# A change to a kernel

A Trainium2 kernel in raw Bass. Each change is traced through the code before it is run; then its result is given, and at the end why.

## The inputs

From the reference program:

~~~python
D_MODEL = 1024
BATCH = 1
SEQ = 1024
DEPTH = 1
PLE_DIM = 256
EXPAND = 2
D_MIX = EXPAND * D_MODEL
D_HGRN = D_MIX // 2
D_FOX = D_MIX - D_HGRN
HGRN_HEAD_DIM = 128
HGRN_HEADS = D_HGRN // HGRN_HEAD_DIM
FOX_HEAD_DIM = 64
FOX_HEADS = D_FOX // FOX_HEAD_DIM
HGRN_CHUNK = 32
FOX_BLOCK = 128
NORM_EPS = 1e-6
D_IN = 4 * D_HGRN + 4 * D_FOX + FOX_HEADS
SPLIT_POINTS = tuple(D_HGRN * j for j in range(1, 5)) + tuple(4 * D_HGRN + D_FOX * j for j in range(1, 5))
DEPTH_2 = 2
GRID_W = 64
CTX_LEN = 256
N_MIXERS = 2
HEAD_DIM = 64
N_HEADS = D_MODEL // HEAD_DIM
A_KV_HEADS = 4
A_GROUPS = N_HEADS // A_KV_HEADS
A_WINDOW = 128
A_BLOCK = 128
A_INNER = N_HEADS * HEAD_DIM
A_KV_DIM = A_KV_HEADS * HEAD_DIM
A_IN_DIM = 2 * A_INNER + 2 * A_KV_DIM
B_KH_MAX = 8
B_KW = 16
B_QW = 16
B_REG_W = 2 * B_KW
B_INNER = N_HEADS * HEAD_DIM
B_IN_DIM = 4 * B_INNER
ROPE_BASE = 10000.0
LN_EPS = 1e-5
NEG_INF = -1e30
DEEPNORM_ALPHA = (2.0 * DEPTH_2) ** 0.25
N_LAYERS_B = DEPTH_2 // 2
def setup_inputs(seed=0):
    out = dict(first_inputs(seed))
    for name, value in second_inputs(seed + 1).items():
        if name != "x":
            out[name + "_2"] = value
    return out
def setup_inputs(seed=0):
    import zlib
    import numpy as np
    out = dict(_drawn_inputs(seed))
    spreads = {}
    factors = {'b_ada_2': 8.0, 'a_sink_2': 45.56, 'b_rel_bias_2': 4.457, 'ctx_2': 2.828}
    for name, (base, spread) in spreads.items():
        noise = np.random.default_rng([zlib.crc32(name.encode()), seed]).standard_normal(out[name].shape)
        drawn = base * np.exp(spread * noise) if base else spread * noise
        out[name] = __import__('jax').numpy.asarray(drawn.astype(out[name].dtype))
    for name, factor in factors.items():
        out[name] = (out[name] * factor).astype(out[name].dtype)
    return out
~~~

## The kernel

This version passes the check below. Parts that the changes do not touch are left out, as marked.

~~~python
from contextlib import ExitStack
import numpy as np
import concourse.bass as bass
from concourse import mybir
F32 = mybir.dt.float32
F32R = mybir.dt.float32r
ALU = mybir.AluOpType
ACT = mybir.ActivationFunctionType
AX = mybir.AxisListType.X
ds = bass.ds
P = 128
T = 1024
D = 1024
C = 256
TC = T + C
KT = D // P
CH = 512
PLE = 256
HG = 8
PAIRS = 8
# ... lines 21 to 28 left out
ADA_UNITS = 48
# ... lines 30 to 33 left out
U_FOX = U_FZ + 2
U_OUT = U_FOX + 4 * PAIRS
U_PLE = U_OUT + 2 * KT
U_GATE = U_PLE + 2
# ... lines 38 to 43 left out
def build_program(nc, a):
    ctx = ExitStack()
    def sb(name, shape, dt=F32, at=None):
        return (at or ctx).enter_context(nc.sbuf_tensor(name, shape, dt))
    def sem(name):
        return ctx.enter_context(nc.semaphore(name))
    with ctx:
        ps = ctx.enter_context(nc.psum_tensor("ps", [P, 8 * CH], F32))
        def bank(b, n=1):
            return ps[:, b * CH:(b + n) * CH]
        h_dram = nc.dram_tensor("residual", [KT, P, TC], F32).ap()
        y_dram = nc.dram_tensor("y_parts", [2, 17, P, TC], F32).ap()
# ... lines 56 to 58 left out
        ada = sb("ada", [P, ADA_UNITS, 2])
# ... lines 60 to 76 left out
        w_used = sem("w_used")
# ... lines 78 to 109 left out
        def project(pe, n, slot, hi, lo, chunks, done, tiles=range(KT), first=0, start=True, stop=True, last=True,
                    ready=None, tiles_outer=False, late=None):
            pe.wait_ge(w_ready, n + 1)
            steps = [(c, i) for c in range(len(chunks)) for i in range(len(tiles))]
            if tiles_outer:
                steps.sort(key=lambda s: s[1])
            for c, i in steps:
                cols, out, waits = chunks[c]
                if i == 0:
                    for s, v in waits:
                        pe.wait_ge(s, v)
                if ready and (c == 0):
                    pe.wait_ge(*ready(i))
                if late and c == 1 and i == len(tiles) - 1:
                    pe.wait_ge(*late)
                for p, (w, u) in enumerate(((whi, hi), (whi, lo), (wlo, hi))):
                    mm = pe.matmul(out, w(slot, tiles[i]), u[:, first + i, cols],
                                   start=start and i == 0 and p == 0,
                                   stop=stop and i == len(tiles) - 1 and p == 2)
                if i == len(tiles) - 1:
                    mm.then_inc(w_used if last and c == len(chunks) - 1 else done, 1)
# ... lines 131 to 139 left out
        def split_unit(pool, s):
# ... lines 141 to 143 left out
            pool.tensor_tensor(w_lo[:, s, :], raw[:, s, :], w_hi[:, s, :].bitcast(F32),
                               ALU.subtract).then_inc(w_ready, 1)
        def stream_splits(pool):
# ... lines 147 to 150 left out
            with pool.Fori(1, UNITS // 2) as i:
                for s in range(2):
                    pool.wait_ge(raw_loaded[s], i * 16 + 16)
                    pool.wait_ge(w_used, i * 2 + (s - 1))
# ... lines 155 to 164 left out
        def norm1_act(act):
# ... lines 166 to 173 left out
            for k in range(KT):
                act.wait_ge(n1_scaled, k + 1)
                nc.scalar.copy(u_hi[:, k, :], x_sb[:, k, :]).then_inc(n1_hi, 1)
# ... lines 177 to 182 left out
        def norm1_dve(dve):
# ... lines 184 to 191 left out
            def low(k):
                dve.wait_ge(n1_hi, k + 1)
                dve.tensor_tensor(u_lo[:, k, :], x_sb[:, k, :], u_hi[:, k, :].bitcast(F32),
                                  ALU.subtract).then_inc(u_ready, 1)
            for k in range(KT):
                dve.scalar_tensor_tensor(x_sb[:, k, :], x_sb[:, k, :], vecs[:, V_NORM + k:V_NORM + k + 1],
                                         bank(6, 2), ALU.mult, ALU.mult).then_inc(n1_scaled, 1)
# ... lines 199 to 259 left out
        def hgrn_pe(pe):
# ... lines 261 to 266 left out
            with pe.Fori(0, HG) as h:
                n = h * 4 + U_HGRN
                def unit(j, b, waits):
                    project(pe, n + j, j % 2, u_hi, u_lo,
                            [(slice(c * CH, c * CH + CH), bank(b + c), waits if c == 0 else []) for c in range(2)],
                            h_chunk, ready=(lambda k: (u_ready, k + 1)) if j == 0 else None)
# ... lines 273 to 282 left out
                for what in (h_k, h_q, h_sg):
                    pe.wait_ge(what, h + 1)
# ... lines 285 to 317 left out
        def hgrn_act(act):
# ... lines 319 to 323 left out
            def high_part(h):
                act.wait_ge(h_yt, h + 1)
                act.wait_ge(h_spill, h * 32)
                nc.scalar.copy(yh_hi[:], o_n[:]).then_inc(h_hi, 1)
# ... lines 328 to 333 left out
            with act.Fori(0, HG) as h:
                act.wait_ge(h_chunk, h * 4 + 1)
                act.wait_ge(w_used, h * 4 + 1)
# ... lines 337 to 354 left out
                act.wait_ge(w_used, h * 4 + 2)
                nc.scalar.activation(q_t[:], bank(2, 2), ACT.Copy, scale=float(P) ** -0.5).then_inc(h_q, 1)
                spill(h)
                act.wait_ge(h_chunk, h * 4 + 3)
                act.wait_ge(w_used, h * 4 + 3)
                nc.scalar.copy(i_t[:], bank(4, 2)).then_inc(h_it, 1)
                act.wait_ge(h_chunk, h * 4 + 4)
                act.wait_ge(w_used, h * 4 + 4)
                nc.scalar.activation(silu_h[:], bank(0, 2), ACT.Silu).then_inc(h_sg, 1)
                act.wait_ge(h_tr, h * 2 + 1)
                nc.scalar.copy(i_tok[:].rearrange("p j t -> p (j t)"), bank(6, 2)).then_inc(h_tok, 1)
                act.wait_ge(h_tr, h * 2 + 2)
                nc.scalar.copy(k_tok[:].rearrange("p j t -> p (j t)"), bank(6, 2)).then_inc(h_tok, 1)
# ... lines 368 to 376 left out
        def hgrn_dve(dve):
# ... lines 378 to 382 left out
            dve.tensor_tensor(lnom[:], lb_in, lb_in, ALU.subtract).then_inc(lb_set, 1)
# ... lines 384 to 396 left out
            def low_part(h):
                dve.wait_ge(h_hi, h + 1)
                dve.tensor_tensor(yh_lo[:], o_n[:], yh_hi[:].bitcast(F32), ALU.subtract).then_inc(h_lo, 1)
            with dve.Fori(0, HG) as h:
# ... lines 401 to 411 left out
                dve.tensor_scalar(t_a[:], t_a[:], head_vec[:, 1:2], None, ALU.add).then_inc(h_t2, 1)
# ... lines 413 to 425 left out
                for lv in range(LEVELS):
# ... lines 427 to 431 left out
                    dve.tensor_tensor(e[:, :, 1, :], b[:, :, 1, :], mid, ALU.subtract).then_inc(h_e, 1)
                bt = b128[:].rearrange("p (j t) -> p j t", t=P)
                dve.tensor_tensor(k_out[:].rearrange("p (j t) -> p j t", t=P),
                                  bt[:, :, P - 1:P].broadcast_to([P, 8, P]), bt, ALU.subtract).then_inc(h_e, 2)
# ... lines 436 to 464 left out
                for lv in range(LEVELS):
# ... lines 466 to 473 left out
                    add = ps[:, 6 * CH + lv * P:6 * CH + (lv + 1) * P]
                    if lv == 0:
                        dve.wait_ge(h_ds, h + 1)
                        dve.tensor_copy(states[:, 0, :], add).then_inc(h_s, 1)
                    else:
                        dve.scalar_tensor_tensor(states[:, lv, :], states[:, lv - 1, :], tile_decay[:, lv:lv + 1],
                                                 add, ALU.mult, ALU.add).then_inc(h_s, 1)
# ... lines 481 to 488 left out
        class Attention:
# ... lines 490 to 516 left out
            def plan(self, ahead):
# ... lines 518 to 520 left out
                def add(group, eng, cost):
# ... lines 522 to 689 left out
            def free(self, b):
# ... lines 691 to 693 left out
            def finish_act(self, act, it, y_index, cols):
                act.wait_ge(self.copied["dve"], (it + 1) * self.copies["dve"])
                act.wait_ge(self.spilled, it * 32)
                nc.scalar.copy(self.y_hi[:], self.y[:]).then_inc(self.hi_done, 1)
# ... lines 698 to 701 left out
            def finish_dve(self, dve, it):
                dve.wait_ge(self.hi_done, it + 1)
                dve.tensor_tensor(self.y_lo[:], self.y[:], self.y_hi[:].bitcast(F32),
                                  ALU.subtract).then_inc(self.lo_done, 1)
        def rows_of(hd):
            return slice(hd * HD, hd * HD + HD)
        class Flow:
            LEAD = ("V",)
            def __init__(self, name, segments, shared, by_parts, follows=None, banks=(0, 2, 4, 6)):
# ... lines 711 to 713 left out
                def signal(what):
                    return sem(f"flow_{what}")
# ... lines 716 to 794 left out
            def plan(self, before, turns, final, tables, last_fill):
# ... lines 796 to 798 left out
                FULL = 3 * KT
# ... lines 800 to 826 left out
                ready = self.chunks[-1]["out"]
                for it, units in enumerate(turns):
# ... lines 829 to 842 left out
                    def fill_to(n):
                        n = min(n, FULL * len(fill))
                        while at["fill"] < n:
                            part = min(n - at["fill"], FULL - at["fill"] % FULL)
# ... lines 847 to 946 left out
                    ready = self.chunks[-1]["out"]
            def free(self, b):
                return [[(self.shifted, self.count["S"]), (self.freed, self.count["G"]), (self.left, self.count["seg"]),
                         self.chunks[-1 if (self.chunks[-1]["seq"] - b) % 2 == 0 else -2]["out"]][b // 2]]
            def projections(self, pe, hi, lo, ready, before):
                for ch in self.chunks:
# ... lines 953 to 960 left out
                    for k in range(KT):
                        if ready and ch["seq"] == 0:
                            pe.wait_ge(*ready(k))
                        for p, (w, u) in enumerate(((whi, hi), (whi, lo), (wlo, hi))):
                            mm = pe.matmul(ps[:, b:b + ch["n"]], w(slot, k), u[:, k, ch["c0"]:ch["c0"] + ch["n"]],
                                           start=k == 0 and p == 0, stop=k == KT - 1 and p == 2)
                            if k == KT - 1 and p == 2:
                                mm.then_inc(w_used if ch["last"] else self.chunk, 1)
# ... lines 969 to 972 left out
            def pe(self, pe, steps, flow, before):
                for step in steps:
# ... lines 975 to 977 left out
                    elif step[0] == "S":
                        s = step[1]
                        pe.wait_ge(self.shifted, s["n"] - 1)
                        if s["head"]:
                            pe.wait_ge(*s["ready"])
# ... lines 983 to 996 left out
                    elif step[0] == "T":
# ... lines 998 to 1006 left out
                        elif g["kind"] == "P":
                            pe.wait_ge(self.exped, g["exped"])
                            for j, (hd, qi, l0) in enumerate(g["items"]):
# ... lines 1010 to 1018 left out
                    elif step[0] == "V":
# ... lines 1020 to 1025 left out
                        for j, (p0, n, vb, hd, o0) in enumerate(g["adds"]):
                            for part, pt in enumerate((self.pt_hi, self.pt_lo)):
                                mm = pe.matmul(ps[:, o + o0:o + o0 + n], self.v[:, vb, kv if self.shared else hd, :],
                                               pt[:, g["high"] % 2, p0:p0 + n],
                                               start=g["starts"] and j == 0 and part == 0,
                                               stop=g["ends"] and j == len(g["adds"]) - 1 and part == 1)
# ... lines 1032 to 1035 left out
            def act(self, act, steps, evacuate, load):
                for step in steps:
# ... lines 1038 to 1044 left out
                    elif step[0] == "T" and step[1]["kind"] != "N":
# ... lines 1046 to 1048 left out
                        if g["kind"] == "P":
                            w = P * len(g["items"])
                            nc.scalar.copy(self.pt_hi[:, g["high"] % 2, 0:w], ps[:, t:t + w]).then_inc(self.high, 1)
                        else:
                            b0, n = g["chunk"]["c0"] // P, g["chunk"]["n"]
                            nc.scalar.copy(self.v[:, b0:b0 + n // P, :, 0:HD],
                                           ps[:, t:t + n].rearrange("p (j h d) -> p j h d", h=2, d=HD)
                                           ).then_inc(self.high, 1)
                    elif step[0] == "E":
                        act.wait_ge(*step[1]["done"])
                        evacuate(act, step[1])
                    elif step[0] == "M":
# ... lines 1061 to 1064 left out
                        nc.scalar.copy(self.o_other[0:HD, :], ps[HD:P, o:o + 2 * P])
                        nc.scalar.copy(self.o_other[HD:P, :], ps[0:HD, o + 2 * P:o + CH]).then_inc(self.moved, 1)
                    elif step[0] == "W":
                        act.drain()
                        nc.scalar.activation(self.silu[:], self.silu[:], ACT.Silu).then_inc(self.gated, 1)
                    elif step[0] == "Y":
                        _, it, cols = step
                        act.wait_ge(self.gathered, self.y_parts(it, cols))
                        act.wait_ge(self.spilled, 32 * (self.turns0 + it))
                        nc.scalar.copy(self.y_hi[:, cols], self.y[:, cols]).then_inc(self.hi_done, 1)
                    elif step[0] == "D":
                        self.spill(act, step[1], step[2])
                    elif step[0] == "L":
                        load(act, step[1], step[2])
            def spill(self, act, it, cols):
                act.wait_ge(self.lo_done, self.y_parts(it, cols))
                done = self.spilled_early if cols in self.early else self.spilled
                for part, src in ((0, self.y_hi[:].bitcast(F32)), (1, self.y[:])):
                    act.dma_start(y_dram[part, self.y_index(it), :, cols], src[:, cols]).then_inc(done, 16)
            def y_parts(self, it, cols):
# ... lines 1085 to 1088 left out
            def dve(self, dve, steps, start, masks, evacuate, load):
                for step in steps:
                    if step[0] == "S":
# ... lines 1092 to 1098 left out
                        for i in range(len(rows[0])):
# ... lines 1100 to 1102 left out
                            for hd in range(2):
# ... lines 1104 to 1107 left out
                                ins = dve.tensor_tensor_reduce(
                                    self.l_of(s["seg"], s["qi"], hd)[:, l0:l0 + n], ps[:, o:o + n], mask, -1.0,
                                    start(s["it"], hd) if first else self.nm[:, u, k:k + 1], ALU.add, ALU.min,
                                    self.nm[:, u, 0:1] if end else self.nm[:, u, k + 1:k + 2])
                        ins.then_inc(self.shifted, 1)
                    elif step[0] == "T":
                        g = step[1]
                        t = (self.t_bank + g["n"] % 2) * CH
                        if g["kind"] == "P":
                            dve.wait_ge(self.high, g["high"])
                            w, i = P * len(g["items"]), g["high"] % 2
                            dve.tensor_tensor(self.pt_lo[:, i, 0:w], ps[:, t:t + w], self.pt_hi[:, i, 0:w].bitcast(F32),
                                              ALU.subtract).then_inc(self.freed, 1)
                        elif g["kind"] == "VT":
                            dve.wait_ge(self.high, g["high"])
                            b0, n = g["chunk"]["c0"] // P, g["chunk"]["n"]
                            dve.tensor_tensor(self.v[:, b0:b0 + n // P, :, HD:P],
                                              ps[:, t:t + n].rearrange("p (j h d) -> p j h d", h=2, d=HD),
                                              self.v[:, b0:b0 + n // P, :, 0:HD].bitcast(F32),
                                              ALU.subtract).then_inc(self.freed, 1)
# ... lines 1128 to 1132 left out
                    elif step[0] == "I":
# ... lines 1134 to 1140 left out
                    elif step[0] == "O":
# ... lines 1142 to 1146 left out
                        dve.tensor_tensor(y[0:HD], ps[0:HD, o:o + 2 * P], self.o_other[0:HD, :], ALU.add)
                        dve.tensor_tensor(y[HD:P], ps[HD:P, o + 2 * P:o + CH], self.o_other[HD:P, :],
                                          ALU.add).then_inc(self.left, 1)
                    elif step[0] == "E":
                        evacuate(dve, step[1])
                    elif step[0] == "Y":
# ... lines 1153 to 1157 left out
                    elif step[0] == "D":
                        _, it, cols = step
                        y = self.y[:, cols]
                        dve.wait_ge(self.hi_done, self.y_parts(it, cols))
                        dve.tensor_tensor(y, y, self.y_hi[:, cols].bitcast(F32),
                                          ALU.subtract).then_inc(self.lo_done, 1)
                    elif step[0] == "B":
# ... lines 1165 to 1178 left out
        fox.y_first = 1 + HG
# ... lines 1180 to 1198 left out
        def fz_pe(pe):
            pe.wait_ge(h_sc, 8 * HG)
            project(pe, U_FZ, 0, u_hi, u_lo, [(slice(c * CH, c * CH + CH), bank(2 + c), []) for c in range(2)], h_chunk)
            pe.wait_ge(w_ready, U_FZ + 2)
            pe.drain().then_inc(w_used, 1)
        def fz_act_part(act):
            act.wait_ge(h_spill, 32 * (HG + 1))
            act.dma_start(fb[:], a["fox_fb"]).then_inc(fb_loaded, 16)
            act.wait_ge(h_chunk, 4 * HG + 1)
            act.wait_ge(w_used, U_FZ + 1)
# ... lines 1209 to 1220 left out
        def fz_dve(dve):
            dve.wait_ge(h_spill, 32 * (HG + 1))
# ... lines 1223 to 1226 left out
            dve.scalar_tensor_tensor(nf_t[r], nf_t[r], 0.0, nf[r], ALU.min, ALU.subtract)
            dve.drain()
            dve.tensor_tensor_scan(nf[r], nf_b[r, 0, :], nf_t[r], 0.0, ALU.mult, ALU.subtract)
# ... lines 1230 to 1235 left out
        def fox_pe(pe):
            def before(ch):
                return [(h_yt, HG + 1)] if ch["seq"] == 0 else []
# ... lines 1239 to 1242 left out
        def fox_act(act):
            def evacuate(act, ch):
# ... lines 1245 to 1248 left out
                elif ch["kind"] == "K":
                    act.wait_ge(fox.scored, ch["scored"])
                    nc.scalar.copy(fox.k_hi[0][:, cols], src).then_inc(fox.high_out, 1)
                elif ch["kind"] == "V":
                    nc.scalar.copy(fox.vt[:, cols], src).then_inc(fox.act_out, 1)
                else:
                    nc.scalar.copy(fox.silu[:, cols], src).then_inc(fox.act_out, 1)
# ... lines 1256 to 1269 left out
        def fox_dve(dve):
            def evacuate(dve, ch):
                src, cols = fox.projected(ch), slice(ch["c0"], ch["c0"] + ch["n"])
                if ch["kind"] == "Q":
                    dve.wait_ge(fox.high_out, ch["out"][1])
                    dve.scalar_tensor_tensor(fox.q_lo[:, cols], src, HD ** -0.5, fox.q_hi[:, cols].bitcast(F32),
                                             ALU.mult, ALU.subtract).then_inc(fox.dve_out, 1)
                elif ch["kind"] == "K":
                    dve.wait_ge(fox.high_out, ch["out"][1])
                    dve.tensor_tensor(fox.k_lo[0][:, cols], src, fox.k_hi[0][:, cols].bitcast(F32),
                                      ALU.subtract).then_inc(fox.dve_out, 1)
            def load(dve, it, hd):
# ... lines 1282 to 1284 left out
                dve.tensor_tensor(nf_tri[:, hd, :].rearrange("p (b t) -> p b t", t=P),
                                  nf_b[:, hd, :].rearrange("p (b t) -> p b t", t=P),
                                  consts[:, K_TRI:K_TRI + P].unsqueeze(1).broadcast_to([P, 8, P]), ALU.add)
                dve.drain()
            def masks(it, s, hd):
                w, l0 = s["blk"]["width"], s["blk"]["pieces"][s["piece"]]["l0"]
                full, end = min(w - P, l0 + CH), min(w, l0 + CH)
                return (([(l0, full - l0, nf_b[:, hd, l0:full])] if full > l0 else [])
                        + ([(full, P, nf_tri[:, hd, full:end])] if end > full else []))
            dve.memset(fox_top[:], 3e38)
            fox.dve(dve, fox.lead, None, masks, evacuate, load)
            for hd in range(2):
                load(dve, 0, hd)
            for steps in fox.turns:
                fox.dve(dve, steps, lambda it, hd: fox_top[:], masks, evacuate, load)
        block1.close()
        ph4 = ctx.enter_context(ExitStack())
        y_parts = [(sb(f"y_hi{i}", [P, KT, T], F32R, ph4), sb(f"y_lo{i}", [P, KT, T], F32R, ph4)) for i in range(2)]
        h_area = ctx.enter_context(ExitStack())
        h_sb = sb("h_sb", [P, KT, T], at=h_area)
        x_in = sb("x_in", [P, 2, T], at=h_area)
        ctx_in = sb("ctx_in", [P, KT, C], at=h_area)
        assert 2 * T == KT * C
        p_in = ctx_in[:].rearrange("p k t -> p (k t)")
        cond = h_sb[:, 4:6, :]
# ... lines 1310 to 1318 stand in the diff
        x4_loaded = sem("x4_loaded")
        o_chunk = sem("o_chunk")
        o_added = sem("o_added")
        ph4b = ctx.enter_context(ExitStack())
        r_hi = sb("r_hi", [P, KT, T], F32R, ph4b)
        r_lo = sb("r_lo", [P, KT, T], F32R, ph4b)
        ple = sb("ple", [P, KT, T], at=ph4b)
        p_hi = sb("p_hi", [P, 2, T], F32R, ph4b)
        p_lo = sb("p_lo", [P, 2, T], F32R, ph4b)
        sig = sb("sig", [P, 1, T], at=ph4b)
        sq4 = sb("sq4", [P, T], at=ph4b)
        acc4 = sb("acc4", [P, T], at=ph4b)
        ph4b.close()
        p_loaded = sem("p_loaded")
        p_hi_set = sem("p_hi_set")
        p_lo_set = sem("p_lo_set")
        h_hi_set = sem("h_hi_set")
        h_lo_set = sem("h_lo_set")
        ple_chunk = sem("ple_chunk")
        ple_done = sem("ple_done")
        g_chunk = sem("g_chunk")
        g_sig = sem("g_sig")
        g_added = sem("g_added")
        def two_chunks(b, waits):
            return [(slice(c * CH, c * CH + CH), bank(b + c), waits if c == 0 else []) for c in range(2)]
        def modulation(dve, l):
            units = slice(24 * l, 24 * l + 24)
            ln_b = vecs[:, V_LNB:V_LNB + KT].unsqueeze(2).broadcast_to([P, KT, 2])
            dve.tensor_tensor(adv[:, units], ada[:, units], vecs[:, V_BADA:V_BADA + ADA_UNITS][:, units].unsqueeze(2)
                              .broadcast_to([P, 24, 2]), ALU.add)
            if l == 0:
                dve.memset(gates[:, 0, :, 2], 0.0)
            else:
                dve.tensor_scalar(gates[:, 1, :, 2], vecs[:, V_LNB:V_LNB + KT], ALPHA, None, ALU.mult)
            dve.drain()
            dve.tensor_scalar(mod_g[:, l], adv[:, 24 * l + 8:24 * l + 16, :], 1.0, None, ALU.add)
            dve.tensor_copy(gates[:, l, :, 0:2], adv[:, 24 * l + 16:24 * l + 24, :])
            dve.drain()
            if l == 0:
                dve.tensor_copy(mod_shift[:, 0], adv[:, 0:8, :])
                dve.tensor_tensor(mod_g[:, 0, :, 0], mod_g[:, 0, :, 0], vecs[:, V_FINAL:V_FINAL + KT], ALU.mult)
            else:
                dve.tensor_tensor(mod_shift[:, 1], mod_g[:, 1], ln_b, ALU.mult)
                dve.drain()
                dve.tensor_tensor(mod_shift[:, 1], mod_shift[:, 1], adv[:, 24:32, :], ALU.add)
                dve.tensor_tensor(mod_g[:, 1], mod_g[:, 1], vecs[:, V_LNG:V_LNG + KT].unsqueeze(2)
                                  .broadcast_to([P, KT, 2]), ALU.mult)
            dve.drain()
        def load_hgrn_parts(sp):
            sp.wait_ge(w_used, U_OUT)
            sp.wait_ge(h_spill, 32 * (HG + 1))
            for k in range(KT):
                for part in range(2):
                    sp.dma_start(y_parts[0][part][:, k, :].bitcast(F32), y_dram[part, 1 + k, :, 0:T]
                                 ).then_inc(y4_loaded[0], 16)
        def out1_pe(pe):
            with pe.Fori(0, 2) as i:
                for r in range(2):
                    pe.wait_ge(y4_loaded[r], 16 * 16)
                    for m in range(4):
                        free = [(o_added, i * (m + 1))] + fox.free(2 * m) + fox.free(2 * m + 1)
                        project(pe, i * 8 + (U_OUT + 4 * r + m), m % 2, *y_parts[r],
                                two_chunks(2 * m, [] if r else free), o_chunk, start=r == 0, stop=r == 1)
# ... lines 1382 to 1422 stand in the diff
                    ins.then_inc(ada_done, 1)
                    if (n + 1) % 12 == 0:
                        dve.drain()
# ... lines 1426 to 1441 stand in the diff
            pe.wait_ge(h_lo_set, KT)
            pe.wait_ge(ple_done, KT)
            with pe.Fori(0, KT // 2) as i:
                for m in range(2):
                    free = [(g_sig, i * 2 + (m - 1))] if m else [(g_sig, i * 2)]
                    project(pe, i * 2 + (U_GATE + m), m, r_hi, r_lo, two_chunks(2 * m, free), g_chunk)
# ... lines 1448 to 1457 stand in the diff
            act.dma_start(ctx_in[:], a["ctx_t"]).then_inc(ctx_loaded, 16)
            for m in range(KT):
                act.wait_ge(ple_chunk, 2 * (m + 1) - (m + 1) // 4)
                act.wait_ge(w_used, U_PLE + (m + 1) // 4)
                nc.scalar.copy(ple[:, m, :], bank(2 * (m % 2), 2)).then_inc(ple_done, 1)
            with act.Fori(0, KT // 2) as i:
                for m in range(2):
                    act.wait_ge(g_chunk, i * 2 + (m + 1))
                    act.wait_ge(w_used, i * 2 + (U_GATE + m + 1))
                    nc.scalar.activation(sig[:, 0, :], bank(2 * m, 2), ACT.Sigmoid).then_inc(g_sig, 1)
                    act.wait_ge(g_added, i * 2 + (m + 1))
                    act.wait_ge(n4_acc, i * 2 + m)
# ... lines 1470 to 1478 stand in the diff
                                  ALU.subtract).then_inc(h_lo_set, 1)
            dve.wait_ge(ple_done, KT)
            dve.memset(acc4[:], 0.0)
            with dve.Fori(0, KT // 2) as i:
                for m in range(2):
                    dve.wait_ge(g_sig, i * 2 + (m + 1))
                    row = lambda t: t[:, ds(i * 2 + m, 1), :].rearrange("p a t -> p (a t)")
                    dve.tensor_tensor(sig[:, 0, :], sig[:, 0, :], row(ple), ALU.mult)
                    dve.drain()
                    dve.tensor_tensor(row(h_sb), row(h_sb), sig[:, 0, :], ALU.add).then_inc(g_added, 1)
                    dve.wait_ge(n4_sq, i * 2 + (m + 1))
                    dve.tensor_tensor(acc4[:], acc4[:], sq4[:], ALU.add).then_inc(n4_acc, 1)
        ph4c = ctx.enter_context(ExitStack())
        diag4 = sb("diag4", [P, T], at=ph4c)
        ph4c.close()
        n4_sq = sem("n4_sq")
        n4_acc = sem("n4_acc")
        n4_mean = sem("n4_mean")
        n4_h = sem("n4_h")
        h_stored = sem("h_stored")
        ctx_loaded = sem("ctx_loaded")
        def norm4_act(act):
            act.wait_ge(n4_mean, 1)
            standard_deviations(act, T, 4, small[:, 1:2])
        def store_h3(act):
            for k in range(KT):
                act.wait_ge(n4_h, k + 1)
                act.dma_start(h_dram[k, :, 0:T], h_sb[:, k, :]).then_inc(h_stored, 16)
            act.wait_ge(ctx_loaded, 16)
            act.dma_start(h_dram[:, :, T:TC].rearrange("k p t -> p k t"), ctx_in[:]).then_inc(h_stored, 16)
# ... lines 1509 to 1515 left out
        def scale_h3(dve):
            for k in range(KT):
                dve.scalar_tensor_tensor(h_sb[:, k, :], h_sb[:, k, :], vecs[:, V_FINAL + k:V_FINAL + k + 1],
                                         bank(6, 2), ALU.mult, ALU.mult).then_inc(n4_h, 1)
        class Layer:
            def __init__(self, l, name, n_out, cols, first=None, by_parts=False):
# ... lines 1522 to 1539 left out
                for what in () if first else ("y_first", "y_early", "y_last", "res_loaded", "chunk", "gated", "added", "summed",
                                              "mean_sum", "centred", "sq_set", "sq_sum", "normed"):
                    self.sems[what] = sem(f"layer_{what}")
# ... lines 1543 to 1554 left out
            def load_parts(self, sp, mixer):
                sp.wait_ge(w_used, self.n_out)
                def load(k, cols, done):
                    for part, dst in ((0, self.yh), (1, self.yl)):
                        sp.dma_start(dst[:, k, cols].bitcast(F32), y_dram[part, k, :, cols]).then_inc(done, 16)
# ... lines 1560 to 1568 left out
            def pe(self, pe, mixer):
                last = (self.y_last, 32 * (self.l + 1))
                def ready(k):
                    return (self.y_first, 32 * (KT - 1) * (self.l + 1)) if k < KT - 1 else (
                        (self.y_early, 32 * len(mixer.early)) if self.by_parts else last)
                with pe.Fori(0, KT // 2) as i:
                    for m in range(2):
                        free = [w for b in (range(3) if m == 0 else range(3, 8)) for w in mixer.free(b)]
                        project(pe, i * 2 + (self.n_out + m), m, self.yh, self.yl,
                                self.span(3 * m, free + [(self.gated, i * 2 + (self.base + max(m - 1, 0)))]), self.chunk,
                                ready=ready, tiles_outer=m == 0 and not self.by_parts,
# ... lines 1580 to 1605 left out
            def dve(self, dve):
                l = self.l
                dve.memset(self.acc[:], 0.0)
                for k in range(KT):
# ... lines 1610 to 1612 left out
                    dve.wait_ge(w_used, self.n_out + k + 1)
                    ins = dve.tensor_scalar(self.tmp[:, 0, 0:T], ps[:, 3 * m * CH:3 * m * CH + T],
                                            gate[:, 0:1], gate[:, 2:3], ALU.mult, ALU.add)
# ... lines 1616 to 1621 left out
                    dve.scalar_tensor_tensor(self.h[:, k, :], self.res[:, m, :], ALPHA, self.tmp[:, 0, :],
                                             ALU.mult, ALU.add).then_inc(self.added, 1)
                    dve.drain()
                    dve.tensor_tensor(self.acc[:], self.acc[:], self.h[:, k, :], ALU.add).then_inc(self.summed, 1)
                dve.wait_ge(self.mean_sum, l + 1)
                for k in range(KT):
                    dve.tensor_tensor(self.h[:, k, :], self.h[:, k, :], self.flat(3), ALU.subtract
# ... lines 1629 to 1636 left out
        class Modulated:
# ... lines 1638 to 1649 left out
            def ready(self, k):
# ... lines 1651 to 1653 left out
            def part(self, i):
                return (slice(0, T), slice(T, TC))[i]
            def act(self, act, i):
                for k in range(KT):
# ... lines 1658 to 1660 left out
                    nc.scalar.activation(self.hi[:, k, self.part(i)], self.u[:, s % 2, 0:n], ACT.Identity,
                                         bias=mod_shift[:, self.l, k, i:i + 1]).then_inc(self.hi_set, 1)
            def dve(self, dve, i):
                n = (T, C)[i]
                def low(k):
                    s = i * KT + k
                    dve.wait_ge(self.hi_set, self.base + s + 1)
                    dve.scalar_tensor_tensor(self.lo[:, k, self.part(i)], self.u[:, s % 2, 0:n],
                                             mod_shift[:, self.l, k, i:i + 1], self.hi[:, k, self.part(i)].bitcast(F32),
                                             ALU.add, ALU.subtract).then_inc(self.lo_set, 1)
# ... lines 1671 to 1682 left out
        mod_a = Modulated(0, "wa", x_in, lambda k, i: ctx_in[:, k, :] if i else h_sb[:, k, :],
                          lambda i: None if i else bank(6, 2))
# ... lines 1685 to 1715 left out
        def wa_pe(pe):
            with pe.Fori(0, 2) as j:
                def unit(i, b, waits):
                    project(pe, j * 10 + (U_A + i), i % 2, mod_a.hi, mod_a.lo,
                            layer_a.span(b, waits, [mod_a.ctx_ready()]), wa.chunk, ready=mod_a.ready)
# ... lines 1721 to 1737 left out
        def wa_act(act):
            with act.Fori(0, 2) as j:
                def copied(i, b, scale=1.0, to=wa.y[:]):
                    act.wait_ge(wa.chunk, j * 20 + 2 * (i + 1))
                    act.wait_ge(w_used, j * 10 + (U_A + i + 1))
# ... lines 1743 to 1749 left out
                nc.scalar.copy(wa_v[:], ps[:, 0:TC].rearrange("p (j t) -> p j t", t=P)).then_inc(a_vc, 1)
                act.wait_ge(a_turned, j * 5 + 1)
                for kk in range(2):
                    for half in range(2):
                        ins = nc.scalar.copy(wa_k2a[kk][rows_of(half), :], wa.y[rows_of(kk), :])
                ins.then_inc(a_hi, 1)
                act.wait_ge(a_lo, j * 5 + 1)
                for g in range(4):
# ... lines 1758 to 1760 left out
                    for hd in range(2):
                        ins = nc.scalar.copy(wa.q2[hd][rows_of(hd), :], wa.y[rows_of(hd), :])
                    ins.then_inc(a_hi, 1)
                    act.wait_ge(wa.chunk, j * 20 + 2 * (4 + 2 * g))
                    act.wait_ge(w_used, j * 10 + (U_A + 4 + 2 * g))
# ... lines 1766 to 1768 left out
        def wa_dve(dve):
# ... lines 1770 to 1772 left out
            with dve.Fori(0, 2) as j:
                def rotate(i, n, it):
# ... lines 1775 to 1783 left out
                    dve.tensor_tensor(wa.y[:, 0:T], wa.y[:, 0:T], wa_shuf, ALU.add).then_inc(a_turned, 1)
                rotate(1, j * 8, j * 4)
                dve.wait_ge(a_hi, j * 5 + 1)
                for kk in range(2):
                    r = rows_of(kk)
                    for half in range(2):
                        ins = dve.tensor_tensor(wa_k2b[kk][rows_of(half), :], wa.y[r, :],
                                                wa_k2a[kk][r, :].bitcast(F32), ALU.subtract)
# ... lines 1792 to 1855 left out
        def nb_act(act):
            def evacuate(act, ch):
# ... lines 1858 to 1861 left out
                elif ch["kind"] == "K":
                    act.wait_ge(nb.scored, ch["scored"])
                    nc.scalar.copy(nb.k_hi[0][:, cols], src).then_inc(nb.high_out, 1)
                elif ch["kind"] == "V":
                    nc.scalar.copy(nb.vt[:, cols], src).then_inc(nb.act_out, 1)
                else:
                    nc.scalar.copy(nb.silu[:, cols], src).then_inc(nb.act_out, 1)
# ... lines 1869 to 1879 left out
        def nb_dve(dve):
            def evacuate(dve, ch):
                src, cols = nb.projected(ch), slice(ch["c0"], ch["c0"] + ch["n"])
                if ch["kind"] == "Q":
                    dve.wait_ge(nb.high_out, ch["out"][1])
                    dve.scalar_tensor_tensor(nb.q_lo[:, cols], src, HD ** -0.5, nb.q_hi[:, cols].bitcast(F32),
                                             ALU.mult, ALU.subtract).then_inc(nb.dve_out, 1)
                elif ch["kind"] == "K":
                    dve.wait_ge(nb.high_out, ch["out"][1])
                    dve.tensor_tensor(nb.k_lo[0][:, cols], src, nb.k_hi[0][:, cols].bitcast(F32),
                                      ALU.subtract).then_inc(nb.dve_out, 1)
# ... lines 1891 to 1934 left out
        def _(sp):
            for i in range(4):
                sp.dma_start(x_sb[:, 2 * i:2 * i + 2, :], a["x_t"][:, 2 * i:2 * i + 2, :]).then_inc(x_loaded[i], 16)
# ... lines 1938 to 1986 left out
        def _(dve):
# ... lines 1988 to 1995 left out
            dve.wait_ge(ctx_loaded, 16)
# ... lines 1997 to 2067 left out
    for part in range(4):
# ... lines 2069 to 2103 left out
~~~

## The check

Each version is built for the chip and then run in the instruction-level simulator with its race detector on. The run must end, and the outputs must be finite and agree with the reference within bounds. A version can fail by a data race, a semaphore race, a deadlock, NaN or inf, wrong values, a read of memory that it has not written, or a refusal by the build. The simulator fills memory that was never written with NaN and refuses most reads of bytes that still belong to an earlier tile.

## Change 1, to the kernel above

~~~diff
--- before.py
+++ after.py
@@ -1310,9 +1310,11 @@
         ada_pairs = [h_sb[:, 6:8, :], p_in.rearrange("p (u n) -> p u n", u=2)]
         PAIRS_ADA = ADA_UNITS // 2
         OUT1_ORDER = [("pair", p) for p in range(PAIRS_ADA)]
-        for k in range(4):
-            OUT1_ORDER.insert(10 + 3 * k, ("add", k))
+        for k, pairs_before in enumerate((9, 10, 12, 13)):
+            OUT1_ORDER.insert(pairs_before + k, ("add", k))
         OUT1_ORDER += [("add", k) for k in range(4, KT)]
+        def x_slot(k):
+            return k % 2 if k > 4 else 0
         h_area.close()
         ph4.close()
         y4_loaded = [sem("y4_loaded_hgrn"), sem("y4_loaded_fox")]
@@ -1382,41 +1384,53 @@
         def out1_act(act):
             for s, v in fox.quiet():
                 act.wait_ge(s, v)
-            for k in range(KT):
-                for part in range(2):
-                    act.dma_start(y_parts[1][part][:, k, :].bitcast(F32), y_dram[part, 1 + HG + k, :, 0:T]
-                                  ).then_inc(y4_loaded[1], 16)
             for i in range(2):
                 act.dma_start(cond[:, i, :], a["cond"][i:i + 1, :].broadcast_to([P, D])).then_inc(cond_loaded, 16)
             def load_pair(p):
                 act.dma_start(ada_pairs[p % 2], a["w_ada"][2 * p:2 * p + 2].rearrange("u p n -> p u n")
                               ).then_inc(ada_loaded[p % 2], 16)
             def load_x(k):
-                act.dma_start(x_in[:, 0, :], a["x_t"][:, k, :]).then_inc(x4_loaded, 16)
+                act.dma_start(x_in[:, x_slot(k), :], a["x_t"][:, k, :]).then_inc(x4_loaded, 16)
             load_pair(0)
             load_pair(1)
-            load_x(0)
             act.wait_ge(cond_loaded, 32)
             nc.scalar.activation(cond.rearrange("p a t -> p (a t)"), cond.rearrange("p a t -> p (a t)"),
                                  ACT.Silu).then_inc(cond_set, 1)
+            for k in range(KT):
+                for part in range(2):
+                    act.dma_start(y_parts[1][part][:, k, :].bitcast(F32), y_dram[part, 1 + HG + k, :, 0:T]
+                                  ).then_inc(y4_loaded[1], 16)
+            load_x(0)
             for what, n in OUT1_ORDER:
                 if what == "pair" and n + 2 < PAIRS_ADA:
                     act.wait_ge(ada_done, n + 1)
                     load_pair(n + 2)
-                elif what == "add" and n + 1 < KT:
-                    act.wait_ge(o_added, n + 1)
-                    load_x(n + 1)
                 elif what == "pair" and n == PAIRS_ADA - 1:
                     act.wait_ge(ada_done, PAIRS_ADA)
+                    load_x(5)
                     act.dma_start(p_in, a["p_t"].rearrange("p s t -> p (s t)")).then_inc(p_loaded, 16)
+                elif what == "add" and n < 4 or n == 4:
+                    act.wait_ge(o_added, n + 1)
+                    load_x(n + 1 if n < 4 else 6)
+                elif what == "add" and n == 5:
+                    act.wait_ge(o_added, 6)
+                    load_x(7)
+            act.wait_ge(p_loaded, 16)
+            nc.scalar.copy(p_hi[:].rearrange("p s t -> p (s t)"), p_in).then_inc(p_hi_set, 1)
+        def low_embeddings(dve):
+            dve.wait_ge(p_hi_set, 1)
+            dve.tensor_tensor(p_lo[:].rearrange("p s t -> p (s t)"), p_in,
+                              p_hi[:].bitcast(F32).rearrange("p s t -> p (s t)"), ALU.subtract).then_inc(p_lo_set, 1)
         def out1_dve(dve):
+            dve.memset(ada[:, ADA_UNITS - KT:, 1], 0.0)
             dve.wait_ge(cond_set, 1)
             for what, n in OUT1_ORDER:
                 if what == "pair":
                     dve.wait_ge(ada_loaded[n % 2], 16 * (n // 2 + 1))
                     for j in range(2):
                         w = ada_pairs[n % 2][:, j, :]
-                        for i, out in ((0, x_in[:, 1, :]), (1, w)):
+                        outs = ((0, x_in[:, 1, :]), (1, w))
+                        for i, out in outs if 2 * n + j < ADA_UNITS - KT else outs[:1]:
                             dve.drain()
                             ins = dve.tensor_tensor_reduce(out, w, cond[:, i, :], 1.0, small[:, 0:1], ALU.mult, ALU.add,
                                                            ada[:, 2 * n + j, i:i + 1])
@@ -1426,16 +1440,18 @@
                         modulation(dve, n // 12)
                 else:
                     i, m = n // 4, n % 4
+                    if n == KT - 1:
+                        low_embeddings(dve)
                     dve.wait_ge(x4_loaded, 16 * (n + 1))
                     dve.wait_ge(o_chunk, 8 * i + 4 + m + 1)
                     dve.wait_ge(w_used, 8 * i + U_OUT + 4 + m + 1)
-                    dve.tensor_tensor(h_sb[:, n, :], bank(2 * m, 2), x_in[:, 0, :], ALU.add).then_inc(o_added, 1)
+                    dve.tensor_tensor(h_sb[:, n, :], bank(2 * m, 2), x_in[:, x_slot(n), :], ALU.add).then_inc(o_added, 1)
         def ple_pe(pe):
             pe.wait_ge(p_lo_set, 1)
             for half in range(2):
                 for m in range(4):
                     j = 4 * half + m
-                    free = [(ple_done, j - 1)] if j >= 2 else [(o_added, KT)]
+                    free = [(ple_done, j - 1)] if j >= 2 else [(o_added, 5 + j)]
                     project(pe, U_PLE + half, half, p_hi, p_lo, two_chunks(2 * (m % 2), free), ple_chunk,
                             tiles=(2 * m, 2 * m + 1), last=m == 3)
         def gate_pe(pe):
@@ -1448,10 +1464,6 @@
         def ple_act(act):
             act.wait_ge(w_used, U_OUT + 12)
             for k in range(KT):
-                if k == KT - 1:
-                    act.wait_ge(o_added, KT)
-                    act.wait_ge(p_loaded, 16)
-                    nc.scalar.copy(p_hi[:].rearrange("p s t -> p (s t)"), p_in).then_inc(p_hi_set, 1)
                 act.wait_ge(o_added, k + 1)
                 nc.scalar.copy(r_hi[:, k, :], h_sb[:, k, :]).then_inc(h_hi_set, 1)
             act.wait_ge(p_lo_set, 1)
@@ -1470,9 +1482,6 @@
                     nc.scalar.activation(sq4[:], h_sb[:, ds(i * 2 + m, 1), :].rearrange("p a t -> p (a t)"),
                                          ACT.Square).then_inc(n4_sq, 1)
         def ple_dve(dve):
-            dve.wait_ge(p_hi_set, 1)
-            dve.tensor_tensor(p_lo[:].rearrange("p s t -> p (s t)"), p_in,
-                              p_hi[:].bitcast(F32).rearrange("p s t -> p (s t)"), ALU.subtract).then_inc(p_lo_set, 1)
             for k in range(KT):
                 dve.wait_ge(h_hi_set, k + 1)
                 dve.tensor_tensor(r_lo[:, k, :], h_sb[:, k, :], r_hi[:, k, :].bitcast(F32),
~~~

### Trace

1. The hunks, in order.
 - `OUT1_ORDER` and `x_slot`: add 0..3 now follow 9, 10, 12 and 13 pairs, and x tiles alternate over `x_in` slots 0 and 1 from k = 5.
 - `out1_act`: the y loads and `load_x(0)` move after the Silu; `load_x(5)`, `(6)` and `(7)` are issued at new points on `x4_loaded`; the `p_hi` copy moves here.
 - `low_embeddings`: takes the `p_lo` subtraction.
 - `out1_dve`: memsets `ada` units 40..47, column 1, and skips the i = 1 reduction there; calls `low_embeddings` before add 7; reads `x_in[:, x_slot(n), :]`.
 - `ple_pe`: waits `(o_added, 5 + j)` for j = 0, 1.
 - `ple_act` and `ple_dve`: lose the `p_hi` and `p_lo` blocks, with their waits on `o_added` KT, `p_loaded` and `p_hi_set`.

2. The order. There are 24 pairs. Insertion at 9, 11, 14, 16 gives pairs 0..8, add 0, pair 9, add 1, pairs 10 and 11, add 2, pair 12, add 3, pairs 13..23, adds 4..7. Does ACT stall before a pair DVE needs? Item pair n waits `ada_done` n + 1 and loads n + 2. Before add 3, item pair 12 has loaded 14 and item 11 has loaded 13. DVE reaches add 3 after pair 12, so `o_added` 4 arrives once PE finishes unit m = 3. PE for i = 0 needs only the y loads, `fox.free` and the split weights (`w_ready`). No cycle shows.

3. The ACT branches. Pair 22 falls past the first test (24 is not below 24) and matches none of the others. `what == "add" and n < 4 or n == 4` could match pair 4, but pair 4 takes the first branch. Adds 0..3 issue x1..x4, pair 23 issues x5, add 4 issues x6, add 5 issues x7. Each tile is loaded once.

4. Slot bytes. x5 goes to slot 1, which the reductions use as scratch; ACT first waits `ada_done` PAIRS_ADA = 24, so that scratch is finished. x6 into slot 0 waits `o_added` 5, after add 4 read slot 0. x7 into slot 1 waits `o_added` 6, after add 5 read slot 1. Buffer reuse closes.

5. Are the counts on `x4_loaded` still sound? DVE waits `dve.wait_ge(x4_loaded, 16 * (n + 1))`. Formerly x(n+1) was issued only after `o_added` n + 1, hence after DVE had seen x(n) fully landed, so one DMA was in flight on that semaphore.
 Now x4 is issued after `o_added` 4, when the count is 64. ACT goes on through pairs 13..23, waiting only on `ada_done`, which rests on the separate `ada_loaded` semaphores. Then it issues `load_x(5)`. DVE has not waited for 80 at that point: add 4 follows pair 23. Nothing establishes that x4 finished before x5 was issued.
 Add 4 waits for 80 = 64 + 16. Increments of x5 can supply part of that 16. The Trainium skill's DMA page says completion is not FIFO per issuing engine, and warns that two DMAs in flight sharing a semaphore can let the lower wait pass before the earlier one has landed. Being on one ACT queue is no remedy.

6. Does the same happen later? x6 is issued after `o_added` 5, when only 80 has been waited for, so x5 may still be in flight: the wait for 96 can be met by increments of x5 and x6. x7 is issued after `o_added` 6 (96 seen), with x6 possibly in flight: the wait for 112 is ambiguous too. The wait for 128 in add 7 is a full total. Three waits, 80, 96 and 112, can be met by different increments. The printed code elsewhere separates such loads (`x_loaded[i]`, `raw_loaded[s]`, `ada_loaded[p % 2]`) or waits for the whole total (`y4_loaded`, 256).

7. The moved `p_hi` copy. `h_area` and `ph4` close before `ph4b` opens, so with stack reuse `r_hi`, `r_lo` and `ple` (32 KiB each) lie on `y_hi0`, `y_lo0` and `y_hi1`. `p_hi` then begins at 96 KiB, on `y_lo1` k = 0, 1; `p_lo` lies on k = 2, 3. The whole of `ph4b` is 96 + 16 + 12 = 124 KiB, below `h_sb` at 128 KiB.
 Who still reads `y_lo1`? PE units i = 1, r = 1, m = 0..3, numbered U_OUT + 12..15. The copy now follows `act.wait_ge(o_added, 6)` and `act.wait_ge(p_loaded, 16)`. Add 5 waited `w_used` 8 + U_OUT + 4 + 1 + 1 = U_OUT + 14, so units through U_OUT + 13 are done. Units 14 and 15 read all eight tiles of `y_lo1` and nothing orders them before the copy. The removed `act.wait_ge(o_added, KT)` did. This is a second fault, a data race.
 `p_lo`, written after add 6, is similarly unordered with unit 15.

8. The removed `ple_dve` block. `low_embeddings` waits `p_hi_set` before add 7. ACT's copy needs `o_added` 6 and `p_loaded`, neither dependent on add 7, so there is no deadlock. `p_in` is loaded after `ada_done` 24, so its earlier pair data are finished with.

9. `ple_pe`. Banks 0 and 1 were last read by add 4 (`o_added` 5), banks 2 and 3 by add 5 (`o_added` 6). `5 + j` matches, and `p_lo_set` comes later anyway. Closed.

10. The `ada` memset. Units 40..47, column 1, feed `gates[:, 1, :, 1]`, the second layer's context gate. The memset precedes `modulation(dve, 1)` with drains between, so the bytes are written. The printed gate use takes `gate[:, 0:1]` and `gate[:, 2:3]`; a context use for layer 1 would stand in left-out lines. `ins` remains the last reduction of each pair, after a drain, so `ada_done` is still sound.

11. The moved y loads. PE waits `y4_loaded[r]` for 256, all sixteen DMAs, and `fox.quiet()` still precedes them. Cond and pair loads coming first only delays them. Closed.

12. Weighing. Two faults follow from printed lines. The x4/x5 overlap on `x4_loaded` is met first, at add 4's wait for 80. The `p_hi` write over `y_lo1` comes after add 5. Both are missing orderings on every build, although actual timing may hide wrong data. The forecast is a semaphore race on `x4_loaded`, with the data race on `y_lo1` as the alternative should the detector accept DMA increments of one queue as ordered.

Verdict before the run: it fails with a semaphore race (chance of passing: 5 in 100).

### Result

The version failed with a semaphore race.

~~~text
SemaphoreRace: DVE (I-20641) waits for semaphore $181 x4_loaded >= 96, which can be met by Activation (I-1509) (incremented it to 96) and also by Activation (I-1512) (incremented it to 112): on hardware the wait may pass after either.
~~~

## Trying a fix

Step 6 found it: DVE's wait for 96 is add 5's, I-1509 is x5 and I-1512 x6. One wait in `load_x` serves every tile, including step 5's 80 and step 6's 112. Step 7's race is mended too: the copy needs `w_used` U_OUT + 16.

~~~diff
--- before.py
+++ after.py
@@ -1391,4 +1391,6 @@
                               ).then_inc(ada_loaded[p % 2], 16)
             def load_x(k):
+                if k:
+                    act.wait_ge(x4_loaded, 16 * k)
                 act.dma_start(x_in[:, x_slot(k), :], a["x_t"][:, k, :]).then_inc(x4_loaded, 16)
             load_pair(0)
@@ -1417,4 +1419,5 @@
                     load_x(7)
             act.wait_ge(p_loaded, 16)
+            act.wait_ge(w_used, U_OUT + 16)
             nc.scalar.copy(p_hi[:].rearrange("p s t -> p (s t)"), p_in).then_inc(p_hi_set, 1)
         def low_embeddings(dve):
~~~

Each x tile is now issued after the previous one's full count, so every uncounted increment follows the counted ones. The `p_hi` copy now follows PE units U_OUT + 14 and 15, and `p_lo` follows through `p_hi_set`. Those units need no add after `o_added` 4, so waiting before add 7 closes no cycle. No semaphore is added. What remains is a fault in left-out lines, such as a layer 1 context gate use, which seems unlikely. Chance of passing: 88 in 100.

The patched version passed the check.

The run confirms that ordering each load behind the previous total removes the race; the patched version was not run on a chip. The patch cures that fault and keeps the new order, but x6 can no longer overlap x5, nor x7 overlap x6. The new wait supplies a missing order only before x6 and x7. x1 to x4 already followed `o_added`, and x5 already followed x4 through the pair loads, as shown below, so step 5's 80 needed no mending. The `w_used` wait was not run alone, so it is not proven. The forecast's remark on layer 1's context gate guessed at left-out lines.

## Why change 1 failed

The rule comes from the message and the Trainium skill's DMA page: when two DMAs in flight share a semaphore, the earlier one's wait can pass before its data has landed. An uncounted increment is safe if it is ordered after the wait, or after the increments that the wait counts. The passing kernel issued `load_x(n + 1)` after `o_added` n + 1, so DVE had already waited for x(n). That page reports stale reads on trn2, so on a chip add 5 might read slot 1 before x5 lands.

The trace in hindsight. The forecast before the first run was right. Step 6 decided it: x6 is issued "when only 80 has been waited for". Step 5 is false in "Nothing establishes that x4 finished before x5 was issued". The loads of pairs 15 to 23 were issued behind x4 on the same ACT queue, and DVE waited for their full counts before `ada_done` 24 let x5 go. By the same page, an increment lands only after every earlier write from its DMA engine, and loads over 128 partitions, as x4 and the pairs are, use all sixteen engines. So x4 had landed, and step 6's "Three waits, 80, 96 and 112" are only 96 and 112. The report fits this: DVE meets the wait for 80 first, and the message names 96.

Step 12 is not borne out where it says the overlap "is met first, at add 4's wait for 80": the reported wait is add 5's.

Step 7's second fault, `p_hi` over `y_lo1` while units U_OUT + 14 and 15 may read it, was shown by no run. The patched version orders the copy after those units, and its pass does not tell whether the check would have reported that race. Step 10's context-gate use rests on left-out lines.

To carry over. When DMA loads that share a completion semaphore are issued earlier, check each wait that counts only some of them: every later load's increments must be ordered after that wait or after the increments that it counts. Otherwise wait for the previous total before the next issue, give each slot in flight its own semaphore, or wait only for the whole total.
